# A change to a kernel

A Trainium2 kernel in Tile. Each change is traced through the code before it is run; then its result is given, and at the end why.

## The inputs

From the reference program:

~~~python
D_MODEL = 1024
BATCH = 1
SEQ = 1024
DEPTH = 1
CHUNK = 64
D_INNER = 2 * D_MODEL
SSD_HEAD_DIM = 64
SSD_HEADS = D_INNER // SSD_HEAD_DIM
SSD_GROUPS = 8
SSD_STATE = 128
SSD_CONV = 4
SSD_CONV_DIM = D_INNER + 2 * SSD_GROUPS * SSD_STATE
CONF_DIM = D_MODEL
CONF_KERNEL = 31
PEER_HEADS = 8
PEER_N_KEYS = 128
PEER_EXPERTS = PEER_N_KEYS * PEER_N_KEYS
PEER_TOPK = 16
PEER_KEY_DIM = 256
PEER_HALF = PEER_KEY_DIM // 2
PEER_TOKEN_BLOCK = 128
PLE_DIM = 256
COL_Z = D_INNER
COL_XBC = COL_Z + SSD_CONV_DIM
COL_DT = COL_XBC + SSD_HEADS
COL_GLU = COL_DT + 2 * CONF_DIM
COL_GA = COL_GLU + D_MODEL
IN_COLS = COL_GA + D_MODEL
EPS = 1e-6
kernel_name = "hybrid_ssd_conformer_peer_block"
_first_inputs = setup_inputs
_narrow_inputs = setup_inputs
~~~

The reference program's inputs, by name, type and shape:

~~~text
x: float32 [1, 1024, 1024]
p: float32 [1, 1, 1024, 256]
norm_mix_w: float32 [1, 1024]
w_in: float32 [1, 1024, 10272]
conv_ssd_w: float32 [1, 4, 4096]
conv_ssd_b: float32 [1, 4096]
dt_bias: float32 [1, 32]
a_log: float32 [1, 32]
d_skip: float32 [1, 32]
ssd_norm_w: float32 [1, 2048]
w_ssd_out: float32 [1, 2048, 1024]
conv_dw_w: float32 [1, 31, 1024]
conv_dw_b: float32 [1, 1024]
conv_ln_w: float32 [1, 1024]
conv_ln_b: float32 [1, 1024]
w_conv_out: float32 [1, 1024, 1024]
b_conv_out: float32 [1, 1024]
w_o: float32 [1, 1024, 1024]
norm_ffn_w: float32 [1, 1024]
peer_wq: float32 [1, 1024, 2048]
peer_keys: float32 [1, 8, 2, 128, 128]
peer_u: float32 [1, 16384, 1024]
peer_v: float32 [1, 16384, 1024]
norm_ple_w: float32 [1, 1024]
w_ple_gate: float32 [1, 1024, 1024]
w_ple_proj: float32 [1, 256, 1024]
final_norm_w: float32 [1024]
~~~

## The kernel

This version passes the check below. Parts that the changes do not touch are left out, as marked.

~~~python
from collections import deque
from contextlib import ExitStack
from itertools import chain, islice
import concourse.bass as bass
import concourse.tile as tile
from concourse import mybir
F32 = mybir.dt.float32
F32R = mybir.dt.float32r
BF16 = mybir.dt.bfloat16
I32 = mybir.dt.int32
U32 = mybir.dt.uint32
AF = mybir.ActivationFunctionType
OP = mybir.AluOpType
AX = mybir.AxisListType
PSUM = bass.MemoryType.PSUM
DRAM = bass.MemoryType.DRAM
D = 1024
KT = D // 128
S = 1024
TH = 512
NB = TH // 128
HB = NB // 2
Q = TH // 2
NG = 8
NE = 16384
EB = NE // 128
EPS = 1e-6
GB = 32
PCOL = {}
# ... lines 30 to 32 left out
    PCOL[_name] = (_n, _w)
    _n += _w
NPAR = _n
class K:
    def part0(k, tc):
        with tc.tile_pool(name="mid", bufs=1) as k.scope:
            k.begin()
            k.mix(0)
    def begin(k):
        hn = [k.norm_in(0), k.norm_in(1)]
        k.stage("glu")
        k.glu_in(hn)
        k.hn = hn[0]
    def mix(k, h):
        k.stage(f"gates{h}")
        k.ssd_dt(h)
        for i in range(16):
            k.gates_in(h, i)
        k.stage(f"ssd{h}")
        for g in range(NG):
            k.ssd_group(h, g)
        k.stage(f"merge{h}")
        k.merge(h)
    def __init__(self, ctx, nc, tc, I, out):
        self.nc, self.tc, self.I, self.out = nc, tc, I, out
        self.sb = ctx.enter_context(tc.tile_pool(name="sb", bufs=1))
        self.ps = ctx.enter_context(tc.tile_pool(name="ps", bufs=1, space=PSUM))
        self.dr = ctx.enter_context(tc.tile_pool(name="dr", bufs=1, space=DRAM))
        self.scope = self.gp = None
        self.b1 = {"A": 13, "F": 8, "U": 9, "cu": 1, "ca": 1}
        self.b3 = {"F": 6, "G": 2}
        self.b4 = {"F": 4, "G": 2, "A": 17}
        self.bufs = self.b1
        self.taps, self.dgb, self.tcost = (0, 12), 2, 0.3
        self.xeact = False
        self.rawb, self.hlb, self.xkb, self.pb = 3, 3, 9, (3, 3)
        self.chain = (1, 2)
        self.E0, self.G, self.G4, self.vb, self.psb = 48, 2, 4, 4, 4
        self.order = (1, 0)
        self.cq, self.gq, self.sq = deque(), deque(), deque()
        self.cc = self.gc = self.cr = self.gr = 0.0
        self.sr = 0.5
        self.selb = 1
        self.gord = ((0,), (1,))
        self.Y = []
        self.m = None
        self.tl, self.pend = 3, []
        self.vc = 2.0
        self.sc = 0.0
        self.rates = dict(glu=(6.0, 0), gates0=(6.0, 0), ssd0=(2.0, 0), merge0=(2.5, 0), choose0=(1, 0),
                          gates1=(2.0, 4.0), ssd1=(2, 2.0), merge1=(0, 4.0), choose1=(0, 3.0),
                          up=(0, 4.0), down=(0, 3.0))
        self.sr, self.vc, self.E0 = 1.0, 4.0, 112
    @staticmethod
    def run(q, credit):
        while q and credit > 0:
            try:
                credit -= next(q[0])
            except StopIteration:
                q.popleft()
        return min(credit, 0.0) if q else 0.0
    @staticmethod
    def weave(a, b):
        for x in a:
            yield x
            yield from islice(b, 1)
        yield from b
    def tick(self, anchor):
        with self.tc.issue_after(anchor.ins):
            self.cc = self.run(self.cq, self.cc + self.cr)
            self.gc = self.run(self.gq, self.gc + self.gr)
    def flush(self, q):
        self.run(q, 1e9)
    def stage(self, name):
        self.cr, self.gr = self.rates[name]
    def A(self, shape, dtype=F32, tag="A", pool=None):
        t = (pool or self.scope).tile([128, {"cu": 544, "F": 516}.get(tag, 512)], F32, name=tag, tag=tag, bufs=self.bufs[tag])
        n = 1
        for s in shape[1:]:
            n *= s
        v = t[:shape[0], :n]
        if len(shape) == 3:
            v = v.rearrange("p (a b) -> p a b", b=shape[2])
        elif len(shape) == 4:
            v = v.rearrange("p (a b c) -> p a b c", b=shape[2], c=shape[3])
        return v if dtype == F32 else v.bitcast(dtype)
    def rowx(self):
        return self.sb.tile([128, 2, 512], F32R, name="row", tag="row", bufs=8)
    def row(self):
        return self.sb.tile([128, 1024], F32, name="row", tag="row", bufs=8)
    def mmp(self):
        return self.ps.tile([128, 512], F32, name="mm", tag="mm", bufs=self.pb[0])
    def sp(self):
        return self.ps.tile([128, 512], F32, name="sp", tag="sp", bufs=self.pb[1])
    def par(self, name, i, j=None):
        c = PCOL[name][0] + i
        return self.prm[:, c:c + 1]
    def weight(self, src, tag="hl", bufs=None, pool=None):
        nc = self.nc
        raw = self.sb.tile([128, 1024], F32, name="raw", tag="raw", bufs=self.rawb)
        nc.sync.dma_start(raw, src)
        hl = (pool or self.sb).tile([128, 2, 8, 128], F32R, name=tag, tag=tag, bufs=bufs or self.hlb)
        h = hl[:, 0].rearrange("p k c -> p (k c)")
        l = hl[:, 1].rearrange("p k c -> p (k c)")
        nc.scalar.activation(h, raw, AF.Copy)
        self.tick(nc.vector.tensor_tensor(l, raw, h.bitcast(F32), op=OP.subtract))
        return hl
    def split(self, src, t=None):
        if t is None:
            t = self.sb.tile([128, 2, 512], F32R, name="xk", tag="xk", bufs=self.xkb)
        self.nc.scalar.activation(t[:, 0], src, AF.Copy)
        self.nc.vector.tensor_tensor(t[:, 1], src, t[:, 0].bitcast(F32), op=OP.subtract)
        return t
    def mm3(self, ps, w, xs, start=True, stop=True):
        mm = self.nc.tensor.matmul
        n = len(xs)
        for k, x in enumerate(xs):
            mm(ps, w[k][0], x[:, 0], start=start and k == 0, stop=False)
            mm(ps, w[k][0], x[:, 1], start=False, stop=False)
        for k, x in enumerate(xs):
            pe = mm(ps, w[k][1], x[:, 0], start=False, stop=stop and k == n - 1)
        return pe
    @staticmethod
    def wk(hl, ks=range(8)):
        return [(hl[:, 0, k, :], hl[:, 1, k, :]) for k in ks]
    def rstd(self, sq_tiles, n, eps):
        nc = self.nc
        p = self.sp()
        for k, q in enumerate(sq_tiles):
            nc.tensor.matmul(p, self.ones, q, start=k == 0, stop=k == len(sq_tiles) - 1)
        r = self.A([128, 512])
        nc.scalar.activation(r, p, AF.Ln, scale=1.0 / n, bias=eps)
        nc.scalar.activation(r, r, AF.Exp, scale=-0.5)
        return r
    def setup(self):
        nc, sb, I = self.nc, self.sb, self.I
        c = lambda shape, name, dt=F32: sb.tile(shape, dt, name=name)
        self.prm = c([128, NPAR], "prm")
# ... lines 171 to 181 left out
        tp = self.tc.tile_pool(name="tp", bufs=1)
        jp = tp.__enter__().tile([128, 128], I32, name="jp")
        nc.gpsimd.iota(jp, pattern=[[1, 128]], base=0, channel_multiplier=-1)
        self.ident = c([128, 128], "ident")
        nc.vector.tensor_scalar(self.ident, jp, 0.0, None, op0=OP.is_equal)
        self.mask = c([128, 128], "mask")
        nc.vector.tensor_scalar(self.mask, jp, 0.0, None, op0=OP.is_ge)
        tp.__exit__(None, None, None)
        self.m32 = c([128, GB], "m32")
        nc.vector.tensor_tensor(self.m32, self.ident[:, 0:32], self.ident[:, 32:64], op=OP.add)
        nc.vector.tensor_tensor(self.m32, self.m32, self.ident[:, 64:96], op=OP.add)
        nc.vector.tensor_tensor(self.m32, self.m32, self.ident[:, 96:128], op=OP.add)
        self.io16 = c([128, 16], "io16", BF16)
        nc.gpsimd.iota(self.io16, pattern=[[1, 16]], base=0, channel_multiplier=0,
                       allow_small_or_imprecise_dtypes=True)
        self.iop = c([128, 1], "iop")
        nc.gpsimd.iota(self.iop, pattern=[[0, 1]], base=0, channel_multiplier=1,
                       allow_small_or_imprecise_dtypes=True)
        for nm in ("cw", "cb", "dw", "lw", "lb"):
            a, w = PCOL[nm]
            nc.vector.tensor_scalar(self.prm[:, a:a + w], self.prm[:, a:a + w], 0.5, None, op0=OP.mult)
        a, w = PCOL["dw"]
        self.dwl = c([128, w], "dwl")
        nc.scalar.activation(self.dwl.bitcast(F32R), self.prm[:, a:a + w], AF.Copy)
        nc.vector.tensor_tensor(self.dwl, self.prm[:, a:a + w], self.dwl, op=OP.subtract)
        self.nega = c([32, 1], "nega")
        nc.scalar.activation(self.nega, self.hp[:, 1:2], AF.Exp)
        nc.vector.tensor_scalar(self.nega, self.nega, -1.0, None, op0=OP.mult)
        self.hal = c([128, 32, 3], "hal")
        self.zero = c([128, 256], "zero")
        nc.vector.memset(self.zero, 0.0)
        d = lambda shape, name, dt=F32: self.dr.tile(shape, dt, name=name)
        self.Dcv = [d([8, 128, TH], f"Dcv{h}") for h in range(2)]
        self.Dg = [d([16, 128, TH], f"Dg{h}") for h in range(2)]
        self.Dyn = [d([16, 128, TH], f"Dyn{h}") for h in range(2)]
        self.Dac = [d([32, TH], f"Dac{h}") for h in range(2)]
        self.Dh = [d([8, 128, TH], f"Dh{h}") for h in range(2)]
        self.Dxt = [[d([128, D], f"Dxt{h}_{b}") for b in range(NB)] for h in range(2)]
        self.Didx = [[d([128, 128], f"Didx{h}_{b}", I32) for b in range(NB)] for h in range(2)]
        self.Dgt = [[d([128, 128], f"Dgt{h}_{b}") for b in range(NB)] for h in range(2)]
        self.Du = d([8, 128, 30 + S], "Du")
        for i in range(8):
            nc.sync.dma_start(self.Du[i, :, 0:30], self.zero[:, 0:30])
        self.Dhn = d([KT, 128, TH], "Dhn")
        self.Dst = d([16, 128, 128], "Dst")
        self.DG = d([NE * TH, 1], "DG")
        self.Dxd = d([KT, 128, TH], "Dxd")
        self.scat = []
        self.last = [[] for _ in range(NB)]
        self.DZ = d([EB, 128, TH], "DZ")
    def proj(self, i):
        hl = self.weight(self.I["w_in"][i])
        p = self.mmp()
        self.pe = self.mm3(p, self.wk(hl), self.hn)
        return p
    def norm_in(self, h):
        nc = self.nc
        xs, sq = [], []
# ... lines 240 to 248 left out
        for k in range(KT):
            nc.vector.scalar_tensor_tensor(xs[k], xs[k], self.par("nm", k), r, op0=OP.mult, op1=OP.mult)
            hn.append(self.split(xs[k], self.rowx() if h else None))
            if h:
                nc.sync.dma_start(self.Dhn[k], xs[k])
        return hn
    def glu_in(self, hn):
        nc = self.nc
        for i in range(8):
            wb = self.weight(self.I["w_in"][57 + i])
            wa = self.weight(self.I["w_in"][49 + i])
            for h in range(2):
                p = self.mmp()
                self.pe = self.mm3(p, self.wk(wb), hn[h])
                th = self.A([128, 512], tag="F")
                nc.scalar.activation(th, p, AF.Tanh, scale=0.5)
                p = self.mmp()
                self.pe = self.mm3(p, self.wk(wa), hn[h])
                nc.vector.scalar_tensor_tensor(th, th, 1.0, p, op0=OP.add, op1=OP.mult)
                nc.sync.dma_start(self.Du[i, :, 30 + h * TH:30 + (h + 1) * TH], th)
            self.cq.append(self.conv31(0, i))
        self.c1 = [self.conv31(1, i) for i in range(8)]
    def conv31(self, h, i):
        nc, T = self.nc, self.taps[h]
        u = self.A([128, 542], tag="cu")
        nc.sync.dma_start(u, self.Du[i, :, h * TH:h * TH + 542])
        acc = self.A([128, 512], tag="ca")
        if T == 0:
            T = 1
            nc.scalar.activation(acc, u[:, 0:512], AF.Identity, scale=self.par("dw", i * 31), bias=self.par("db", i))
        else:
            n = TH + T - 1
            us = self.scope.tile([128, 2, 544], F32R, name="cs", tag="cs", bufs=1)
            nc.scalar.activation(us[:, 0, :n], u[:, :n], AF.Copy)
            nc.vector.tensor_tensor(us[:, 1, :n], u[:, :n], us[:, 0, :n].bitcast(F32), op=OP.subtract)
            yield 0.6
            p = self.ps.tile([128, 2, 512], F32, name="gv", tag="gv", bufs=1)[:, 0]
            for j in range(T):
                w = self.scope.tile([128, 2, 128], F32R, name="dg", tag="dg", bufs=self.dgb)
                nc.scalar.activation(w[:, 0], self.ident, AF.Copy, scale=self.par("dw", i * 31 + j))
                nc.scalar.activation(w[:, 1], self.ident, AF.Copy, scale=self.dwl[:, i * 31 + j:i * 31 + j + 1])
                with self.tc.issue_after(self.pe.ins):
                    self.mm3(p, [(w[:, 0], w[:, 1])], [us[:, :, j:j + 512]], start=j == 0, stop=j == T - 1)
                yield self.tcost
            nc.scalar.activation(acc, p, AF.Identity, bias=self.par("db", i))
        for j in range(T, 31):
            nc.vector.scalar_tensor_tensor(acc, u[:, j:j + 512], self.par("dw", i * 31 + j), acc,
                                           op0=OP.mult, op1=OP.add)
            yield 0.66
        nc.sync.dma_start(self.Dcv[h][i], acc)
    def gates_in(self, h, i):
        th = self.A([128, 512], tag="F")
        self.nc.scalar.activation(th, self.proj(65 + i), AF.Tanh, scale=0.5)
        self.nc.sync.dma_start(self.Dg[h][i], th)
    def ssd_dt(self, h):
        nc = self.nc
        p = self.proj(48)
        x = self.A([32, 512])
        nc.scalar.activation(x, p[:32], AF.Identity, bias=self.hp[:, 0:1])
        rt = self.A([96, 512])
        e = self.A([32, 512])
        nc.scalar.activation(e, x, AF.Abs)
        nc.scalar.activation(e, e, AF.Exp, scale=-1.0)
        t = self.A([32, 512])
        nc.vector.tensor_scalar(t, e, 2.0, None, op0=OP.add)
# ... lines 314 to 338 left out
        tm = self.scope.tile([128, 4, 96], F32, name="tm", tag="tm", bufs=2)
# ... lines 340 to 359 left out
    def adv(self):
        with self.tc.issue_after(self.pe.ins):
            self.pend = [q for q in self.pend if next(q, 0) is None]
    def ssd_group(self, h, g):
        nc = self.nc
        B = self.conv4(h, 16 + g, self.proj(32 + g), "F")
        self.adv()
        C = self.conv4(h, 24 + g, self.proj(40 + g), "F")
        self.adv()
        G = []
        self.pend.append(self.ssd_keys(B, C, G))
        Y = []
        for i in range(2):
            u = 2 * g + i
            X = self.conv4(h, u, self.proj(16 + u), "U")
# ... lines 375 to 394 left out
        cb = self.A([128, 4, 128], tag="U")
# ... lines 396 to 399 left out
    def ssd_tail(self, Y):
        nc = self.nc
        for _ in range(self.tl):
            yield
        SQ = []
# ... lines 405 to 413 left out
    def ssd_pair(self, h, u, X, z, C, G):
# ... lines 415 to 417 left out
        bt, cb = G
        ac = self.Dac[h]
        ab = self.scope.tile([128, 2, 512], F32, name="ab", tag="ab", bufs=2)
# ... lines 421 to 426 left out
        ee = self.scope.tile([128, 2, 4], F32, name="ee", tag="ee", bufs=2)
# ... lines 428 to 432 left out
        xd = self.A([128, 512])
        nc.vector.tensor_tensor(four(xd), four(p), tm[:, :, h0:h0 + 2, None].to_broadcast([128, 4, 2, 64]),
                                op=OP.mult)
        xe = self.A([128, 512])
        if self.xeact:
            for c in range(NB):
                for j in range(2):
                    q = c * 128 + j * 64
                    nc.scalar.activation(xe[:, q:q + 64], xd[:, q:q + 64], AF.Copy, scale=tm[:, c, 32 + h0 + j:33 + h0 + j])
        else:
            nc.vector.tensor_tensor(four(xe), four(xd),
                                    tm[:, :, 32 + h0:34 + h0, None].to_broadcast([128, 4, 2, 64]), op=OP.mult)
        yield
        p = self.sp()
        for c in range(NB):
            s = slice(c * 128, (c + 1) * 128)
            nc.tensor.matmul(p[:, s], bt[:, c], xe[:, s], start=True, stop=True)
        sh = self.A([128, 4, 128])
        st = [sh[:, c] for c in range(NB)]
        if h == 0:
            nc.gpsimd.memset(st[0], 0.0)
            st.append(self.scope.tile([128, 128], F32, name="se", tag="se", bufs=2))
        else:
            nc.sync.dma_start(st[0], self.Dst[u])
        two = lambda t: t.rearrange("p (j q) -> p j q", q=64)
        for c in range(NB - h):
            nc.vector.tensor_tensor(two(st[c + 1]), two(st[c]), ee[:, :, c:c + 1].to_broadcast([128, 2, 64]), op=OP.mult)
            nc.vector.tensor_tensor(st[c + 1], st[c + 1], p[:, c * 128:(c + 1) * 128], op=OP.add)
        yield
        po = self.sp()
        for c in range(NB):
            s = slice(c * 128, (c + 1) * 128)
            nc.tensor.matmul(po[:, s], st[c], C[:, s], start=True, stop=True)
        nc.vector.tensor_tensor(ea, po, ea, op=OP.mult)
        pd = self.sp()
        M = []
        for j in range(2):
            lt = self.A([128, 4, 128])
            for c in range(NB):
                nc.scalar.activation(lt[:, c], ab[:, j, c * 128:(c + 1) * 128], AF.Relu, scale=-1.0,
                                     bias=tm[:, c, 64 + h0 + j:65 + h0 + j])
            nc.scalar.activation(lt, lt, AF.Exp, scale=-1.0)
            nc.vector.tensor_tensor(lt, lt, cb, op=OP.mult)
            M.append(lt)
# ... lines 477 to 490 left out
    def load(self, src, tag="A"):
        t = self.A([128, 512], tag=tag)
        self.nc.sync.dma_start(t, src)
        return t
# ... lines 495 to 501 left out
        nc.scalar.activation(mu, p, AF.Copy, scale=1.0 / D)
# ... lines 503 to 510 left out
        nc.scalar.activation(r, p, AF.Ln, scale=1.0 / D, bias=self.eps1[:, 0:1])
        nc.scalar.activation(r, r, AF.Exp, scale=-0.5)
# ... lines 513 to 519 left out
    def merge(self, h):
# ... lines 521 to 567 left out
        r = self.A([128, 512])
        nc.scalar.activation(r, p, AF.Ln, scale=1.0 / D, bias=self.eps1[:, 0:1])
        nc.scalar.activation(r, r, AF.Exp, scale=-0.5)
        self.xn = []
        for k in range(KT):
            nc.vector.scalar_tensor_tensor(hs[k], hs[k], self.par("nf", k), r, op0=OP.mult, op1=OP.mult)
            self.xn.append(self.split(hs[k]))
        for k in range(KT):
            nc.sync.dma_start(self.Dxd[k, :, h * Q:(h + 1) * Q], hs[k][:, Q:TH])
            p = self.sp()
            for b in range(HB):
                nc.tensor.transpose(p[:, b * 128:(b + 1) * 128], hs[k][:, b * 128:(b + 1) * 128], self.ident)
            t = self.A([128, HB, 128])
            nc.scalar.activation(t, p[:, :Q].rearrange("p (c l) -> p c l", l=128), AF.Copy)
            for b in range(HB):
                nc.sync.dma_start(self.Dxt[h][b][:, k * 128:(k + 1) * 128], t[:, b])
    def choose(self, h):
        nc = self.nc
        sv = [self.A([128, 512]) for _ in range(NB)]
        wks = self.scope.tile([128, 2, 128], F32, name="wks", tag="wks", bufs=1)
        for t in range(16):
            hl = self.weight(self.I["peer_wq"][t])
            p = self.mmp()
            self.pe = self.mm3(p, self.wk(hl), self.xn)
            q = self.A([128, 512])
            nc.scalar.activation(q, p, AF.Copy)
            ky = self.scope.tile([128, 128], F32, name="ky", tag="ky", bufs=2)
            nc.sync.dma_start(ky, self.I["keys"][t])
            p = self.sp()
            for b in range(NB):
                nc.tensor.matmul(p[:, b * 128:(b + 1) * 128], q[:, b * 128:(b + 1) * 128], ky, start=True, stop=True)
            sc = self.A([128, 4, 128])
            nc.scalar.activation(sc, p.rearrange("p (c l) -> p c l", l=128), AF.Copy)
            for b in range(NB):
                v = sv[b][:, t * 16:t * 16 + 16]
                ix = sv[b].bitcast(U32)[:, 256 + t * 16:256 + t * 16 + 16]
                w = wks[:, b % 2]
                nc.vector.max(v[:, 0:8], sc[:, b])
                nc.vector.max_index(ix[:, 0:8], v[:, 0:8], sc[:, b])
                nc.vector.match_replace(w, v[:, 0:8], sc[:, b], -3.0e38)
                nc.vector.max(v[:, 8:16], w)
                nc.vector.max_index(ix[:, 8:16], v[:, 8:16], w)
        return sv
    def choose_block(self, h, b, svt):
        nc = self.nc
        def w_(n, dt=F32):
            return self.A([128, 512], tag="U").bitcast(dt)[:, :n]
        v = svt[:, 0:256].rearrange("p (h c k) -> p h c k", c=2, k=16)
        sif = w_(256, BF16)
        nc.vector.tensor_copy(sif, svt.bitcast(U32)[:, 256:512])
        sif4 = sif.rearrange("p (h c k) -> p h c k", c=2, k=16)
        bp = w_(256)
        best = bp[:, 0:128].rearrange("p (h k) -> p h k", k=16)
        pos = bp.bitcast(U32)[:, 128:256].rearrange("p (h k) -> p h k", k=16)
        w = w_(112)
        for q in range(2):
            cand = w_(448).rearrange("p (h n) -> p h n", n=112)
            vq = v[:, 4 * q:4 * q + 4]
            nc.vector.tensor_tensor(cand[:, :, 0:64].rearrange("p h (a b) -> p h a b", b=16),
                                    vq[:, :, 0, 0:4, None].to_broadcast([128, 4, 4, 16]),
                                    vq[:, :, 1, None, :].to_broadcast([128, 4, 4, 16]), op=OP.add)
            nc.vector.tensor_tensor(cand[:, :, 64:112].rearrange("p h (a b) -> p h a b", b=4),
                                    vq[:, :, 0, 4:16, None].to_broadcast([128, 4, 12, 4]),
                                    vq[:, :, 1, None, 0:4].to_broadcast([128, 4, 12, 4]), op=OP.add)
            for i in range(4 * q, 4 * q + 4):
                cd = cand[:, i % 4]
                nc.vector.max(best[:, i, 0:8], cd)
                nc.vector.max_index(pos[:, i, 0:8], best[:, i, 0:8], cd)
                nc.vector.match_replace(w, best[:, i, 0:8], cd, -3.0e38)
                nc.vector.max(best[:, i, 8:16], w)
                nc.vector.max_index(pos[:, i, 8:16], best[:, i, 8:16], w)
                yield 1.0
        gt = self.gp.tile([128, 128], F32, name="gate", tag="gate", bufs=4)
        g3 = gt[:].rearrange("p (h k) -> p h k", k=16)
        nc.vector.tensor_tensor(g3, best, best[:, :, 0:1].to_broadcast([128, 8, 16]), op=OP.subtract)
        nc.scalar.activation(gt, gt, AF.Exp)
        sm = self.scope.tile([128, 8], F32, name="sm", tag="sm", bufs=2)
        nc.vector.tensor_reduce(sm, g3, axis=AX.X, op=OP.add)
        nc.vector.reciprocal(sm, sm)
        nc.vector.tensor_tensor(g3, g3, sm[:, :, None].to_broadcast([128, 8, 16]), op=OP.mult)
        yield 1.0
        pu = bp.bitcast(U32)[:, 128:256]
        iw = w_(256, U32)
        nc.vector.tensor_scalar(iw[:, 0:128], pu, 4, None, op0=OP.logical_shift_right)
        nc.vector.tensor_scalar(iw[:, 128:256], pu, 2, None, op0=OP.logical_shift_right)
        f = w_(512)
        nc.vector.tensor_copy(f[:, 0:256], iw)
        nc.vector.tensor_copy(f[:, 256:384], pu)
        a, a2, pf, bb = f[:, 0:128], f[:, 128:256], f[:, 256:384], f[:, 384:512]
        nc.vector.scalar_tensor_tensor(a, a2, -12.0, a, op0=OP.add, op1=OP.max)
        nc.vector.tensor_scalar(a2, a, 4.0, 48.0, op0=OP.mult, op1=OP.add)
        nc.vector.scalar_tensor_tensor(bb, a, 16.0, a2, op0=OP.mult, op1=OP.min)
        nc.vector.tensor_tensor(bb, pf, bb, op=OP.subtract)
        ex = w_(256)
        ab = w_(256, BF16)
        nc.vector.tensor_copy(ab[:, 0:128], a)
        nc.vector.tensor_copy(ab[:, 128:256], bb)
        for c in range(2):
            for q in range(2):
                oh = w_(1024, BF16).rearrange("p (n k) -> p n k", k=16)
                n0 = c * 128 + q * 64
                nc.vector.tensor_tensor(oh, ab[:, n0:n0 + 64, None].to_broadcast([128, 64, 16]),
                                        self.io16[:, None, :].to_broadcast([128, 64, 16]), op=OP.is_equal)
                o4 = oh.rearrange("p (h n) k -> p h n k", n=16)
                nc.vector.tensor_tensor(o4, o4, sif4[:, 4 * q:4 * q + 4, c, None, :].to_broadcast([128, 4, 16, 16]),
                                        op=OP.mult)
                for m in (8, 4, 2):
                    nc.vector.tensor_tensor(oh[:, :, 0:m], oh[:, :, 0:m], oh[:, :, m:2 * m], op=OP.add)
                nc.vector.tensor_tensor(ex[:, n0:n0 + 64], oh[:, :, 0], oh[:, :, 1], op=OP.add)
                yield 2.5
        nc.vector.scalar_tensor_tensor(ex[:, 0:128], ex[:, 0:128], 128.0, ex[:, 128:256], op0=OP.mult, op1=OP.add)
        ei = self.gp.tile([128, 128], I32, name="ei", tag="ei", bufs=4)
        if b >= HB:
            nc.vector.tensor_scalar(ex[:, 0:128], ex[:, 0:128], float(TH), float(h * Q + (b - HB) * 128),
                                    op0=OP.mult, op1=OP.add)
            nc.vector.tensor_scalar(ei, ex[:, 0:128], self.iop[:, 0:1], None, op0=OP.add)
            self.sq.append(self.scatter_block(HB * h + b - HB, ei, gt))
        else:
            nc.vector.tensor_copy(ei, ex[:, 0:128])
            nc.sync.dma_start(self.Didx[h][b], ei)
            nc.sync.dma_start(self.Dgt[h][b], gt)
    def gather_setup(self, h, b):
        nc = self.nc
        ix = self.gp.tile([128, 4, 32], I32, name="ix", tag="ix", bufs=2)
        gt = self.gp.tile([128, 4, 32], F32, name="gt", tag="gt", bufs=2)
        for s in range(4):
            o = slice(32 * s, 32 * s + 32)
            nc.sync.dma_start(ix[o], self.Didx[h][b][:, 32 * s:32 * s + 32].rearrange("(j t) s -> t j s", t=GB))
            nc.sync.dma_start(gt[o], self.Dgt[h][b][:, 32 * s:32 * s + 32].rearrange("(j t) s -> t j s", t=GB))
        act = self.gp.tile([128, 4, 32], F32, name="act", tag="act", bufs=2)
        return h, b, ix, gt, act
    def fetch(self, table, ix, j, s):
        r = self.row()
        m = self.nc.gpsimd.indirect_dma_start(out=r, out_offset=None, in_=self.I[table],
                                          in_offset=bass.IndirectOffsetOnAxis(ap=ix[:, j, s:s + 1], axis=0))
        with self.tc.issue_after(m.ins):
            self.sc = self.run(self.sq, self.sc + self.sr)
        return r
    def gather_up(self, blk):
        h, b, ix, gt, act = blk
        nc = self.nc
        for j in range(4):
            xr = self.gp.tile([128, D], F32, name="xr", tag="xr", bufs=1)
            for s in range(4):
                nc.sync.dma_start(xr[32 * s:32 * s + 32], self.Dxt[h][b][32 * j:32 * j + 32, :])
            for s in range(32):
                r = self.fetch("peer_u", ix, j, s)
                nc.vector.scalar_tensor_tensor(r, r, 1.0, xr, op0=OP.mult, op1=OP.mult, accum_out=act[:, j, s:s + 1])
                yield 1.14
        nc.scalar.activation(act, act, AF.Gelu)
        nc.vector.tensor_tensor(act, act, gt, op=OP.mult)
    def gather_down(self, blk):
        h, b, ix, gt, act = blk
        nc = self.nc
        po = self.ps.tile([128, 2, 512], F32, name="gv", tag="gv", bufs=1)
        for s in range(32):
            if s % 4 == 0:
                sel = self.gp.tile([128, 4, 4, GB], F32, name="sel", tag="sel", bufs=self.selb)
                nc.vector.tensor_tensor(sel, self.m32[:, None, None, :].to_broadcast([128, 4, 4, GB]),
                                        act[:, :, s:s + 4, None].to_broadcast([128, 4, 4, GB]), op=OP.mult)
            rows = [self.fetch("peer_v", ix, j, s) for j in range(4)]
            first = None
            for n in range(2):
                for j in (3, 0, 1, 2):
                    m = nc.tensor.matmul(po[32 * j:32 * j + 32, n, :], sel[:, j, s % 4, :],
                                         rows[j][:, n * 512:(n + 1) * 512], start=s == 0, stop=s == 31)
                    if first is None:
                        first = m
                    else:
                        self.after(m, first, False, "the four column tiles run together")
            yield self.vc
        ot = self.row()
        for n in range(2):
            nc.scalar.activation(ot[:, n * 512:(n + 1) * 512], po[:, n], AF.Copy)
        nc.sync.dma_start(self.Dxt[h][b], ot)
    def gather(self, h, bs):
        blks = []
        for b in bs:
            blks.append(self.gather_setup(h, b))
            yield from self.gather_up(blks[-1])
        for blk in blks:
            yield from self.gather_down(blk)
    def gathered(self):
        nc = self.nc
        hs = []
        for k in range(KT):
            p = self.sp()
            for n in range(NB):
                h, b = divmod(n, HB)
                t = self.A([128, 128])
                nc.sync.dma_start(t, self.Dxt[h][b][:, k * 128:(k + 1) * 128])
                nc.tensor.transpose(p[:, n * 128:(n + 1) * 128], t, self.ident)
            x = self.resid(0, k)
            nc.vector.tensor_tensor(x, x, p, op=OP.add)
            hs.append(x)
        return hs
    def resid(self, s, k, pool=None):
        x = pool.tile([128, 512], F32, name="acc", tag="acc", bufs=8) if pool else self.A([128, 512])
        for h in range(2):
            self.nc.sync.dma_start(x[:, h * Q:(h + 1) * Q], self.Dh[h][k][:, s * Q:(s + 1) * Q])
        return x
    def zero_gates(self, g, behind):
        nc = self.nc
        v = self.DG[:].rearrange("(a p n) o -> a p (n o)", p=128, n=1024)
        for a in range(4 * g, 4 * g + 4):
            m = nc.sync.dma_start(v[a].rearrange("p (r n) -> p r n", n=256), self.zero[:, None, :].to_broadcast([128, 4, 256]))
            self.after(m, behind, True, "spread over the mixing part")
    def scatter_block(self, db, ei, gt):
        nc, tc = self.nc, self.tc
        for c in range(128):
            m = nc.gpsimd.indirect_dma_start(
                out=self.DG[:], out_offset=bass.IndirectOffsetOnAxis(ap=ei[:, c:c + 1], axis=0),
                in_=gt[:, c:c + 1], in_offset=None, compute_op=OP.add)
            i = c // 16 * 16
            prev = self.last[db][i - 16:i] if i else []
            for q in self.scat:
                if q not in prev:
                    tc.declare_no_dep(m.ins, q.ins, reason="other tokens, or other experts of one token")
            for q in prev:
                self.after(m, q, True, "another head's expert may be the same")
            if self.scat:
                self.after(m, self.scat[0], False, "behind the one that waits for the zeros")
            self.last[db].append(m)
            self.scat.append(m)
            yield 1.0
    def after(self, m, q, sync, reason):
        c = mybir.DependencyClass
        r = mybir.DependencyReason
        self.tc.add_manual_dep(m.ins, q.ins.name, mybir.DependencyInfo(c.Sync if sync else c.NoSync,
                                                                       r.DATA if sync else r.SCHED_ONLY),
                               reason=reason)
    def dense_in(self):
        self.dx = [self.split(self.zt(self.Dxd[k], "F")) for k in range(KT)]
    def dense_acc(self):
        self.keep = [self.mmp() for _ in range(self.pb[0])]
        self.acc = [self.resid(1, i, self.ap) for i in range(8)]
        self.n = 0
    def zt(self, src=None, tag="F"):
        z = self.A([128, 512], tag=tag)
        if src is not None:
            self.nc.sync.dma_start(z, src)
        return z
    def dense_up(self, e, tag="F"):
        hl = self.weight(self.I["peer_ut"][e])
        p = self.sp()
        self.pe = self.mm3(p, self.wk(hl), self.dx)
        z = self.zt(tag=tag)
        self.nc.scalar.activation(z, p, AF.Gelu)
        return z
    def dense_down(self, es, zs, fused):
        nc = self.nc
        gv = self.DG[:].rearrange("(e p t) o -> e p (t o)", p=128, t=TH)
        keep = self.keep
        R = len(keep)
        ps, vs = [], []
        for e, z in zip(es, zs):
# ... lines 824 to 830 left out
            if fused:
                ps.append(self.split(z, self.scope.tile([128, 2, 512], F32R, name="pz", tag="pz", bufs=self.psb)))
# ... lines 833 to 839 left out
        G = len(es)
# ... lines 841 to 848 left out
    def finish(self, s, hs):
# ... lines 850 to 863 left out
        nc.scalar.activation(r, p, AF.Ln, scale=1.0 / D, bias=self.eps1[:, 0:1])
        nc.scalar.activation(r, r, AF.Exp, scale=-0.5)
# ... lines 866 to 887 left out
        nc.scalar.activation(r, pq, AF.Ln, scale=1.0 / D, bias=self.eps1[:, 0:1])
        nc.scalar.activation(r, r, AF.Exp, scale=-0.5)
        for i in range(8):
            nc.vector.scalar_tensor_tensor(hs[i], hs[i], self.par("fn", i), r, op0=OP.mult, op1=OP.mult)
            nc.sync.dma_start(cols(self.out[i]), hs[i].rearrange("p (h q) -> p h q", h=2))
def body(nc, tc, I, out, **kw):
    with ExitStack() as ctx:
        k = K(ctx, nc, tc, I, out)
        for n, v in kw.items():
            setattr(k, n, {**getattr(k, n), **v} if isinstance(v, dict) else v)
        k.setup()
        k.gp = ctx.enter_context(tc.tile_pool(name="gp", bufs=1))
        k.down = iter(())
        k.bufs = k.b1
        with tc.tile_pool(name="mid", bufs=1) as k.scope:
            k.begin()
            for h in range(2):
                k.mix(h)
                k.stage(f"choose{h}")
                sv = k.choose(h)
                cb = [k.choose_block(h, b, sv[b]) for b in range(NB)]
                if h == 0:
                    k.hn = [k.split(k.load(k.Dhn[i])) for i in range(KT)]
                    gb = [k.gather(h, bs) for bs in k.gord]
                    k.gq.extend([cb[0], cb[1], k.weave(gb[0], chain(cb[2], cb[3]))] + gb[1:])
                else:
                    k.gq.extendleft([cb[1], cb[0], cb[3], cb[2]])
                    k.gq.append(k.gather(h, (0, 1)))
            k.stage("up")
            k.dense_in()
            for e in range(k.E0):
                nc.sync.dma_start(k.DZ[e], k.dense_up(e))
            k.flush(k.sq)
        k.stage("down")
        k.ap = ctx.enter_context(tc.tile_pool(name="acc", bufs=1))
        k.bufs = k.b3
        with tc.tile_pool(name="dense", bufs=1) as k.scope:
# ... lines 925 to 928 left out
        k.bufs = k.b4
        with tc.tile_pool(name="end", bufs=1) as k.scope:
# ... lines 931 to 937 left out
def layouts(x, p, norm_mix_w, w_in, conv_ssd_w, conv_ssd_b, dt_bias, a_log, d_skip, ssd_norm_w, w_ssd_out,
# ... lines 939 to 941 left out
    A = np.asarray
    c = np.ascontiguousarray
    def fm(a):
        return c(A(a).T.reshape(-1, 128, a.shape[0]).transpose(1, 0, 2))
    def wt(a):
        a = A(a)
        return c(a.reshape(a.shape[0] // 128, 128, a.shape[1] // 128, 128).transpose(2, 1, 0, 3)).reshape(
            a.shape[1] // 128, 128, a.shape[0])
    def vec(a):
        return A(a).reshape(-1, 128).T
    w = A(w_in[0])
    win = np.concatenate([wt(w[:, :6144]), wt(w[:, 6144:6272]), wt(w[:, 6176:])])
    par = np.concatenate([
        vec(norm_mix_w[0]),
        A(conv_ssd_w[0]).T.reshape(32, 128, 4).transpose(1, 0, 2).reshape(128, 128),
        vec(conv_ssd_b[0]), vec(ssd_norm_w[0]),
        A(conv_dw_w[0]).T.reshape(8, 128, 31).transpose(1, 0, 2).reshape(128, 248),
        vec(conv_dw_b[0]), vec(conv_ln_w[0]), vec(conv_ln_b[0]), vec(b_conv_out[0]), vec(norm_ffn_w[0]),
# ... lines 960 to 973 left out
def kernel(**inputs):
# ... lines 975 to 978 left out
    arrays, I = {}, {}
    for name, a in layouts(**inputs).items():
        arrays[f"in_{name}_dram"] = a
        I[name] = nc.dram_tensor(f"in_{name}_dram", a.shape, mybir.dt.from_np(a.dtype), kind="ExternalInput").ap()
    out = nc.dram_tensor("out_0_dram", (8, 128, S), F32, kind="ExternalOutput").ap()
# ... lines 984 to 988 left out
~~~

## The check

Each version is built for the chip and then run in the instruction-level simulator with its race detector on. The run must end, and the outputs must be finite and agree with the reference within bounds. A version can fail by a data race, a semaphore race, a deadlock, NaN or inf, wrong values, a read of memory that it has not written, or a refusal by the build. The simulator fills memory that was never written with NaN and refuses most reads of bytes that still belong to an earlier tile. Tile gives a tile its slot at its first write; tiles of one tag take their slots in the order in which the code first writes them, while other ready work may be reordered; a deadlock over slots is found when the kernel is built. The race detector takes semaphore waits and drains, with what follows from them, as order. Queue order serves between TensorE's matmuls and transposes, except in the row-tile case below; on another engine it does not order a compute instruction's write after an earlier compute instruction's read, whatever the distance. It also counts as data races, when nothing orders them, two engines on one PSUM bank and 32-partition quadrant, reads included; two matmuls from different row tiles of one tiling mode into one bank and quadrant; and two Pool instructions in which different Q7 cores both read or both write the same 16 partitions, the cores being counted from each operand's start partition. A wait on an engine's compute instruction covers its earlier compute instructions. Most reads of SBUF or PSUM bytes last written under another tensor's name are refused, padding included.

## Change 1, to the kernel above

~~~diff
--- before.py
+++ after.py
@@ -63,7 +63,6 @@
         self.b3 = {"F": 6, "G": 2}
         self.b4 = {"F": 4, "G": 2, "A": 17}
         self.bufs = self.b1
-        self.taps, self.dgb, self.tcost = (0, 12), 2, 0.3
         self.xeact = False
         self.rawb, self.hlb, self.xkb, self.pb = 3, 3, 9, (3, 3)
         self.chain = (1, 2)
@@ -72,6 +71,7 @@
         self.cq, self.gq, self.sq = deque(), deque(), deque()
         self.cc = self.gc = self.cr = self.gr = 0.0
         self.sr = 0.5
+        self.blk, self.wv = {}, 4
         self.selb = 1
         self.gord = ((0,), (1,))
         self.Y = []
@@ -92,8 +92,11 @@
                 q.popleft()
         return min(credit, 0.0) if q else 0.0
     @staticmethod
-    def weave(a, b):
+    def weave(a, b, n):
         for x in a:
+            for _ in range(n):
+                yield x
+                x = next(a, 0)
             yield x
             yield from islice(b, 1)
         yield from b
@@ -200,15 +203,11 @@
         for nm in ("cw", "cb", "dw", "lw", "lb"):
             a, w = PCOL[nm]
             nc.vector.tensor_scalar(self.prm[:, a:a + w], self.prm[:, a:a + w], 0.5, None, op0=OP.mult)
-        a, w = PCOL["dw"]
-        self.dwl = c([128, w], "dwl")
-        nc.scalar.activation(self.dwl.bitcast(F32R), self.prm[:, a:a + w], AF.Copy)
-        nc.vector.tensor_tensor(self.dwl, self.prm[:, a:a + w], self.dwl, op=OP.subtract)
         self.nega = c([32, 1], "nega")
         nc.scalar.activation(self.nega, self.hp[:, 1:2], AF.Exp)
         nc.vector.tensor_scalar(self.nega, self.nega, -1.0, None, op0=OP.mult)
         self.hal = c([128, 32, 3], "hal")
-        self.zero = c([128, 256], "zero")
+        self.zero = c([128, 128], "zero")
         nc.vector.memset(self.zero, 0.0)
         d = lambda shape, name, dt=F32: self.dr.tile(shape, dt, name=name)
         self.Dcv = [d([8, 128, TH], f"Dcv{h}") for h in range(2)]
@@ -269,29 +268,12 @@
             self.cq.append(self.conv31(0, i))
         self.c1 = [self.conv31(1, i) for i in range(8)]
     def conv31(self, h, i):
-        nc, T = self.nc, self.taps[h]
+        nc = self.nc
         u = self.A([128, 542], tag="cu")
         nc.sync.dma_start(u, self.Du[i, :, h * TH:h * TH + 542])
         acc = self.A([128, 512], tag="ca")
-        if T == 0:
-            T = 1
-            nc.scalar.activation(acc, u[:, 0:512], AF.Identity, scale=self.par("dw", i * 31), bias=self.par("db", i))
-        else:
-            n = TH + T - 1
-            us = self.scope.tile([128, 2, 544], F32R, name="cs", tag="cs", bufs=1)
-            nc.scalar.activation(us[:, 0, :n], u[:, :n], AF.Copy)
-            nc.vector.tensor_tensor(us[:, 1, :n], u[:, :n], us[:, 0, :n].bitcast(F32), op=OP.subtract)
-            yield 0.6
-            p = self.ps.tile([128, 2, 512], F32, name="gv", tag="gv", bufs=1)[:, 0]
-            for j in range(T):
-                w = self.scope.tile([128, 2, 128], F32R, name="dg", tag="dg", bufs=self.dgb)
-                nc.scalar.activation(w[:, 0], self.ident, AF.Copy, scale=self.par("dw", i * 31 + j))
-                nc.scalar.activation(w[:, 1], self.ident, AF.Copy, scale=self.dwl[:, i * 31 + j:i * 31 + j + 1])
-                with self.tc.issue_after(self.pe.ins):
-                    self.mm3(p, [(w[:, 0], w[:, 1])], [us[:, :, j:j + 512]], start=j == 0, stop=j == T - 1)
-                yield self.tcost
-            nc.scalar.activation(acc, p, AF.Identity, bias=self.par("db", i))
-        for j in range(T, 31):
+        nc.scalar.activation(acc, u[:, 0:512], AF.Identity, scale=self.par("dw", i * 31), bias=self.par("db", i))
+        for j in range(1, 31):
             nc.vector.scalar_tensor_tensor(acc, u[:, j:j + 512], self.par("dw", i * 31 + j), acc,
                                            op0=OP.mult, op1=OP.add)
             yield 0.66
@@ -451,7 +433,7 @@
         st = [sh[:, c] for c in range(NB)]
         if h == 0:
             nc.gpsimd.memset(st[0], 0.0)
-            st.append(self.scope.tile([128, 128], F32, name="se", tag="se", bufs=2))
+            st.append(self.scope.tile([128, 128], F32, name="se", tag="se", bufs=1))
         else:
             nc.sync.dma_start(st[0], self.Dst[u])
         two = lambda t: t.rearrange("p (j q) -> p j q", q=64)
@@ -610,18 +592,19 @@
         return sv
     def choose_block(self, h, b, svt):
         nc = self.nc
-        def w_(n, dt=F32):
-            return self.A([128, 512], tag="U").bitcast(dt)[:, :n]
+        room = self.scope.tile([128, 1856], F32, name="room", tag="room", bufs=1)
+        def w_(at, n, dt=F32):
+            return room[:, at:at + n] if dt != BF16 else room[:, at:at + n // 2].bitcast(BF16)
         v = svt[:, 0:256].rearrange("p (h c k) -> p h c k", c=2, k=16)
-        sif = w_(256, BF16)
+        sif = w_(0, 256, BF16)
         nc.vector.tensor_copy(sif, svt.bitcast(U32)[:, 256:512])
         sif4 = sif.rearrange("p (h c k) -> p h c k", c=2, k=16)
-        bp = w_(256)
+        bp = w_(128, 256)
         best = bp[:, 0:128].rearrange("p (h k) -> p h k", k=16)
         pos = bp.bitcast(U32)[:, 128:256].rearrange("p (h k) -> p h k", k=16)
-        w = w_(112)
+        w = w_(384, 112)
         for q in range(2):
-            cand = w_(448).rearrange("p (h n) -> p h n", n=112)
+            cand = w_(496, 448).rearrange("p (h n) -> p h n", n=112)
             vq = v[:, 4 * q:4 * q + 4]
             nc.vector.tensor_tensor(cand[:, :, 0:64].rearrange("p h (a b) -> p h a b", b=16),
                                     vq[:, :, 0, 0:4, None].to_broadcast([128, 4, 4, 16]),
@@ -637,7 +620,7 @@
                 nc.vector.max(best[:, i, 8:16], w)
                 nc.vector.max_index(pos[:, i, 8:16], best[:, i, 8:16], w)
                 yield 1.0
-        gt = self.gp.tile([128, 128], F32, name="gate", tag="gate", bufs=4)
+        gt = self.gp.tile([128, 128], F32, name="gate", tag="gate", bufs=3)
         g3 = gt[:].rearrange("p (h k) -> p h k", k=16)
         nc.vector.tensor_tensor(g3, best, best[:, :, 0:1].to_broadcast([128, 8, 16]), op=OP.subtract)
         nc.scalar.activation(gt, gt, AF.Exp)
@@ -647,10 +630,10 @@
         nc.vector.tensor_tensor(g3, g3, sm[:, :, None].to_broadcast([128, 8, 16]), op=OP.mult)
         yield 1.0
         pu = bp.bitcast(U32)[:, 128:256]
-        iw = w_(256, U32)
+        iw = w_(944, 256).bitcast(U32)
         nc.vector.tensor_scalar(iw[:, 0:128], pu, 4, None, op0=OP.logical_shift_right)
         nc.vector.tensor_scalar(iw[:, 128:256], pu, 2, None, op0=OP.logical_shift_right)
-        f = w_(512)
+        f = w_(384, 512)
         nc.vector.tensor_copy(f[:, 0:256], iw)
         nc.vector.tensor_copy(f[:, 256:384], pu)
         a, a2, pf, bb = f[:, 0:128], f[:, 128:256], f[:, 256:384], f[:, 384:512]
@@ -658,13 +641,13 @@
         nc.vector.tensor_scalar(a2, a, 4.0, 48.0, op0=OP.mult, op1=OP.add)
         nc.vector.scalar_tensor_tensor(bb, a, 16.0, a2, op0=OP.mult, op1=OP.min)
         nc.vector.tensor_tensor(bb, pf, bb, op=OP.subtract)
-        ex = w_(256)
-        ab = w_(256, BF16)
+        ex = w_(944, 256)
+        ab = w_(1200, 256, BF16)
         nc.vector.tensor_copy(ab[:, 0:128], a)
         nc.vector.tensor_copy(ab[:, 128:256], bb)
         for c in range(2):
             for q in range(2):
-                oh = w_(1024, BF16).rearrange("p (n k) -> p n k", k=16)
+                oh = w_(1328, 1024, BF16).rearrange("p (n k) -> p n k", k=16)
                 n0 = c * 128 + q * 64
                 nc.vector.tensor_tensor(oh, ab[:, n0:n0 + 64, None].to_broadcast([128, 64, 16]),
                                         self.io16[:, None, :].to_broadcast([128, 64, 16]), op=OP.is_equal)
@@ -676,7 +659,7 @@
                 nc.vector.tensor_tensor(ex[:, n0:n0 + 64], oh[:, :, 0], oh[:, :, 1], op=OP.add)
                 yield 2.5
         nc.vector.scalar_tensor_tensor(ex[:, 0:128], ex[:, 0:128], 128.0, ex[:, 128:256], op0=OP.mult, op1=OP.add)
-        ei = self.gp.tile([128, 128], I32, name="ei", tag="ei", bufs=4)
+        ei = self.gp.tile([128, 128], I32, name="ei", tag="ei", bufs=3)
         if b >= HB:
             nc.vector.tensor_scalar(ex[:, 0:128], ex[:, 0:128], float(TH), float(h * Q + (b - HB) * 128),
                                     op0=OP.mult, op1=OP.add)
@@ -688,13 +671,13 @@
             nc.sync.dma_start(self.Dgt[h][b], gt)
     def gather_setup(self, h, b):
         nc = self.nc
-        ix = self.gp.tile([128, 4, 32], I32, name="ix", tag="ix", bufs=2)
-        gt = self.gp.tile([128, 4, 32], F32, name="gt", tag="gt", bufs=2)
+        ix = self.gp.tile([128, 4, 32], I32, name="ix", tag="ix", bufs=3)
+        gt = self.gp.tile([128, 4, 32], F32, name="gt", tag="gt", bufs=3)
         for s in range(4):
             o = slice(32 * s, 32 * s + 32)
             nc.sync.dma_start(ix[o], self.Didx[h][b][:, 32 * s:32 * s + 32].rearrange("(j t) s -> t j s", t=GB))
             nc.sync.dma_start(gt[o], self.Dgt[h][b][:, 32 * s:32 * s + 32].rearrange("(j t) s -> t j s", t=GB))
-        act = self.gp.tile([128, 4, 32], F32, name="act", tag="act", bufs=2)
+        act = self.gp.tile([128, 4, 32], F32, name="act", tag="act", bufs=3)
         return h, b, ix, gt, act
     def fetch(self, table, ix, j, s):
         r = self.row()
@@ -703,8 +686,8 @@
         with self.tc.issue_after(m.ins):
             self.sc = self.run(self.sq, self.sc + self.sr)
         return r
-    def gather_up(self, blk):
-        h, b, ix, gt, act = blk
+    def gather_up(self, key):
+        h, b, ix, gt, act = self.blk[key] = self.gather_setup(*key)
         nc = self.nc
         for j in range(4):
             xr = self.gp.tile([128, D], F32, name="xr", tag="xr", bufs=1)
@@ -716,8 +699,8 @@
                 yield 1.14
         nc.scalar.activation(act, act, AF.Gelu)
         nc.vector.tensor_tensor(act, act, gt, op=OP.mult)
-    def gather_down(self, blk):
-        h, b, ix, gt, act = blk
+    def gather_down(self, key):
+        h, b, ix, gt, act = self.blk[key]
         nc = self.nc
         po = self.ps.tile([128, 2, 512], F32, name="gv", tag="gv", bufs=1)
         for s in range(32):
@@ -740,13 +723,6 @@
         for n in range(2):
             nc.scalar.activation(ot[:, n * 512:(n + 1) * 512], po[:, n], AF.Copy)
         nc.sync.dma_start(self.Dxt[h][b], ot)
-    def gather(self, h, bs):
-        blks = []
-        for b in bs:
-            blks.append(self.gather_setup(h, b))
-            yield from self.gather_up(blks[-1])
-        for blk in blks:
-            yield from self.gather_down(blk)
     def gathered(self):
         nc = self.nc
         hs = []
@@ -770,7 +746,7 @@
         nc = self.nc
         v = self.DG[:].rearrange("(a p n) o -> a p (n o)", p=128, n=1024)
         for a in range(4 * g, 4 * g + 4):
-            m = nc.sync.dma_start(v[a].rearrange("p (r n) -> p r n", n=256), self.zero[:, None, :].to_broadcast([128, 4, 256]))
+            m = nc.sync.dma_start(v[a].rearrange("p (r n) -> p r n", n=128), self.zero[:, None, :].to_broadcast([128, 8, 128]))
             self.after(m, behind, True, "spread over the mixing part")
     def scatter_block(self, db, ei, gt):
         nc, tc = self.nc, self.tc
@@ -906,13 +882,14 @@
                 k.stage(f"choose{h}")
                 sv = k.choose(h)
                 cb = [k.choose_block(h, b, sv[b]) for b in range(NB)]
+                up = [k.gather_up((h, b)) for b in range(HB)]
+                down = [k.gather_down((h, b)) for b in range(HB)]
                 if h == 0:
                     k.hn = [k.split(k.load(k.Dhn[i])) for i in range(KT)]
-                    gb = [k.gather(h, bs) for bs in k.gord]
-                    k.gq.extend([cb[0], cb[1], k.weave(gb[0], chain(cb[2], cb[3]))] + gb[1:])
+                    k.gq.extend([cb[0], cb[1], k.weave(up[0], chain(cb[2], cb[3]), k.wv), down[0], up[1], down[1]])
                 else:
-                    k.gq.extendleft([cb[1], cb[0], cb[3], cb[2]])
-                    k.gq.append(k.gather(h, (0, 1)))
+                    k.gq.extendleft([up[1], up[0], cb[1], cb[0], cb[3], cb[2]])
+                    k.gq.extend(down)
             k.stage("up")
             k.dense_in()
             for e in range(k.E0):
~~~

### Trace

1. The hunks, in order.
- `__init__`: `taps, dgb, tcost` go; `blk` and `wv = 4` come in.
- `weave(a, b, n)`: each trip yields up to n + 1 items of `a`, then one of `b`.
- `setup`: `dwl` goes; `zero` shrinks to 128 columns.
- `conv31`: the TensorE branch goes, with tags `cs`, `dg` and its use of PSUM tag `gv`.
- `ssd_pair`: tag `se` goes from 2 slots to 1.
- `choose_block`: nine `U` scratch tiles become offsets in one tile `room` of 1856 words, one slot; `gate` and `ei` go from 4 slots to 3.
- `gather_setup`: `ix`, `gt`, `act` go from 2 slots to 3.
- `gather` is split into `gather_up` and `gather_down`, joined through `self.blk`.
- `zero_gates`: 8 × 128 instead of 4 × 256.
- `body`: new queue orders for both halves.

2. `weave`. `up[0]` yields 4 × 32 = 128 times and `cb[2]`, `cb[3]` yield 8 + 1 + 4 = 13 times each. Trip 1 takes items 1 to 5 of `a`, trip 25 items 121 to 125. Trip 26 takes 126 to 128; the next `next(a, 0)` runs the Gelu tail and returns 0, and the other is 0 too. A yield of 0 costs no credit. `b` has given 26 items by then, and `yield from b` runs the tail of `cb[3]`. The tail of `cb[2]` runs in trip 14, after 70 fetches. Nothing is lost.

3. `room`. In words: `sif` 0–128, `bp` 128–384, `w` 384–496, `cand` 496–944, `iw` 944–1200, `f` 384–896, `ex` 944–1200, `ab` 1200–1328, `oh` 1328–1840. Does a reuse destroy live data? `f` covers `w` and part of `cand` after the last `max_index` on them; `ex` covers `iw`, whose last reader is the copy into `f`; `pu`, at 256–384, is untouched. All these are accesses within one tile, so Tile orders them. The end, 1840, is below 1856.

4. `zero`, `conv31`, `se`. The zeroing DMA writes 8 × 128 = 1024 elements per partition, as 4 × 256 did; `Du` reads columns 0–30. In `conv31` the ScalarE start writes all of `acc` with tap 0 and the bias, and taps 1 to 30 follow. `dwl` has no printed reader left. The last use of `se` is in left-out lines of `ssd_pair`. With one slot, the next pair's first write waits for the previous pair's reads, which do not depend on the next pair in any printed line.

5. The queue for h = 0 is `cb[0], cb[1], weave, down[0], up[1], down[1]`. Costs: a block is 8 + 1 + 10 = 19; the weave is 128 × 1.14 + 38 = 184; a down is 32 × 4.0 = 128; `up[1]` is 146. The weave ends at 222, `down[0]` at 350, `up[1]` at 496, `down[1]` at 624.

6. How far has it come when h = 1 extends the queue? `gr` is zero until `gates1`. `weight` ticks once per call. `gates1`: 1 + 16 calls × 4.0 = 68. `ssd1`: 6 projections a group (the z call is in left-out lines, but w_in columns 0–47 hold z, X, B and C) × 8 × 2.0 = 96. `merge1` is left out; three output products of 16, 8 and 8 weight loads would give 32 × 4.0 = 128. `choose1`: 16 × 3.0 = 48, and `k.choose(h)` runs before `extendleft`. The total is about 340, so the head is `down[0]`, about 30 of 32 steps in.

7. The h = 1 order. `extendleft([up[1], up[0], cb[1], cb[0], cb[3], cb[2]])` reverses its list: `cb[2], cb[3], cb[0], cb[1], up[0], up[1]`, then the rest of h = 0's `down[0], up[1], down[1]`, then h = 1's downs. For `ix` and `act`: (0,0), (1,0), (1,1) are live, three slots. Block (0,1) comes fourth, after the rest of `down[0]` for (0,0), so it gets the first slot. Three suffice. `sel` and `po` stay open across the h = 1 ups, which use neither.

8. Does `room` with one slot cross between halves? At 340 the h = 0 weave, ended at 222, has finished with `room`, so every block runs alone. This closes on the credits.

9. `gate` and `ei`, 3 slots. A block with `b >= HB` hands both tiles to `scatter_block`, which reads them in 128 scatters, one per fetch (`self.sr` = 1.0, cost 1.0). Name the gates in code order: g0, g1 (cb0, cb1 of h = 0), g2, g3 (cb2, cb3), then for h = 1 g4 (cb2), g5 (cb3), g6 (cb0), g7 (cb1). g0 and g1 end with the stores to `Dgt`. By the extension the scatters emitted are 58 from the rest of `up[0]` (128 − 70) and about 120 from `down[0]`: 178. So g2 is finished and g3 has had about 50 of 128.

10. Does g6 find a slot? g3 holds one, with about 78 scatters not yet written. g4 and g5 hold the other two, since their scatters stand behind g3's in `sq`. No fetch is emitted by `cb[2]`, `cb[3]`, `cb[0]` or `cb[1]`. So the first write of g6, `nc.vector.tensor_tensor(g3, best, ...)` in `cb[0]`, must wait for the rest of g3's scatters. Later-written work may be scheduled earlier if it is ready, so the question is whether those scatters can be ready.

11. Each is created inside `with self.tc.issue_after(m.ins):`, where `m` is the fetch that carries it. The next fetches come from `up[0]` of h = 1, which is next in the queue. That fetch reads `ix[:, j, s:s + 1]`, loaded by `nc.sync.dma_start(ix[o], self.Didx[h][b]...)` with (1, 0). `Didx[1][0]` is written by `nc.sync.dma_start(self.Didx[h][b], ei)` in that same `cb[0]`, from the seventh `ei`, a tag that stands exactly as `gate` does: three slots held by the same three scatter blocks. So ei of `cb[0]` waits for g3's block's scatters, those wait behind the fetch of `up[0]`, and the fetch waits for that ei. The cycle closes.

12. Did the old order avoid it? There, four slots held g3 to g6, and g7 took g6's slot after its store; and the fetches after the blocks belonged to h = 0's `gather`, independent of the new `ei`. The change removes both ways out.

13. How far could the left-out ticks in `merge` shift this? To be clear of it, all 256 scatters of h = 0 must be out before the extension: 198 fetches after the weave, that is `down[0]` and 70 of `up[1]`, about 430 credits against 340. Even there `up[1]` would stand half done with its `xr` (one slot) live, while `up[0]` of h = 1 wants a new `xr` and takes the eight `row` slots first; another wait in a circle. Only past about 496 would both be clear.

14. Remaining: `fetch`, `gather_down` and the PSUM tag `gv` have unchanged accesses, and `gv` now has one kind of user. No unordered access appears.

15. Weighing. The scratch layout, `weave`, the zeroing and the `ix` count close. The slot cycle of step 11 does not, and it follows from emission order, so it holds for every schedule; only the credit total rests partly on unseen lines, with a wide margin. The forecast is a deadlock over the slots of `gate` and `ei`, found when the kernel is built.

Verdict before the run: it deadlocks (chance of passing: 9 in 100).

### Result

The version deadlocked.

~~~text
DeadlockException: Deadlock detected!
Tile xr_18083 (needed by I-18084, InstDMACopy from kernel.py::695) is waiting for a slot of tag 'xr' (without tag= or offset=, a tile's tag is its name) of pool 'gp' (bufs=1); all of that tag's slots are held by xr_17525.
Tile room_17257 (needed by I-17258, InstTensorCopy from kernel.py::600) is waiting for a slot of tag 'room' (without tag= or offset=, a tile's tag is its name) of pool 'mid' (bufs=1); all of that tag's slots are held by room_17000.
Tile gate_17112 (needed by I-17113, InstTensorTensor from kernel.py::625) is waiting for a slot of tag 'gate' (without tag= or offset=, a tile's tag is its name) of pool 'gp' (bufs=3); all of that tag's slots are held by gate_12999, gate_16633, gate_16889.
Tile ei_17253 (needed by I-17254, InstTensorCopy from kernel.py::669) is waiting for a slot of tag 'ei' (without tag= or offset=, a tile's tag is its name) of pool 'gp' (bufs=3); all of that tag's slots are held by ei_13600, ei_16774, ei_16997.
Tile raw_23677 (needed by I-23678, InstDMACopy from kernel.py::136) is waiting for a slot of tag 'raw' (without tag= or offset=, a tile's tag is its name) of pool 'sb' (bufs=3); all of that tag's slots are held by raw_23443, raw_23478, raw_23642.
If the tiles on a line above must be live at the same time, raise bufs= for their tag or give some of them another tag.
  line 961, in kernel: with tile.TileContext(nc, schedule_with_timeline_sim=True) as tc:
~~~

## Trying a fix

Step 11's cycle: gate_12999 and ei_13600 wait for scatters, gate_16633, gate_16889, ei_16774 and ei_16997 stand behind them, gate_17112 and ei_17253 wait, and xr_17525 stays held. The extendleft order must run cb[0] and cb[1], whose slots return after their stores, before cb[2] and cb[3].

~~~diff
--- before.py
+++ after.py
@@ -889,5 +889,5 @@
                     k.gq.extend([cb[0], cb[1], k.weave(up[0], chain(cb[2], cb[3]), k.wv), down[0], up[1], down[1]])
                 else:
-                    k.gq.extendleft([up[1], up[0], cb[1], cb[0], cb[3], cb[2]])
+                    k.gq.extendleft([up[1], up[0], cb[3], cb[2], cb[1], cb[0]])
                     k.gq.extend(down)
             k.stage("up")
~~~

With one old scatter block still open, cb[0] and cb[1] take the two free slots and return them after their stores; cb[2] and cb[3] take those. Three slots suffice, and up[0] finds its indices written before any fetch. No space is added and the order of the scatters is unchanged. Left are faults that the deadlock hid, such as one in the scratch layout or in left-out readers, which seem unlikely. Chance of passing: 85 in 100.

The patched version passed the check.

The run confirms that blocks (1,0) and (1,1), placed first, cure the fault with three slots of `gate` and `ei`; the patched version was not run on a chip. It gives up having the scattering blocks of h = 1 first in the queue: `cb[2]` and `cb[3]` now wait for slots that the stores of `cb[0]` and `cb[1]` free. Four slots for both tags are another place to mend, but the 1024 bytes per partition must first be freed elsewhere. No run tested the change's other hunks alone.

## Why change 1 failed

The deciding rule comes from the message and the builder's slot order: a tile waits until its tag has a free slot, and the wait cannot end if the reads that would free one depend on that tile.

In the kernel before the change, four slots left room for `cb[0]`, and the next fetches belonged to h = 0's `gather`, which needed no new `ei`.

On a chip. The build stops while the instructions are being ordered, so no program exists and nothing reaches a chip.

The trace in hindsight. Steps 9 to 11 decide it, and they hold. The recount agrees: 58 scatters during the rest of `up[0]` plus 120 in `down[0]` give 178, so 50 of the last block's 128.

Step 6 rested on left-out lines, those of `merge` and of the z call. The single old gate bears it out so far: `cb[3]`'s scatters were unfinished and `cb[2]`'s done, likely as counted.

Step 13's second circle, over `xr` when `up[1]` is half done, was not met; the message's `xr` pair is likely two trips of h = 1's `up[0]`. The patched version still puts h = 1's `up` ahead of what is left of h = 0's queue, so it too relies on `up[1]` not being half done at that point.

To carry over. When a tile waits for a slot that a side queue's reads must free, and those reads are written only behind later fetches, check that none of these fetches needs data from the waiting tile.
